# A change to a kernel

A Trainium2 kernel in raw Bass. Each change is traced through the code before it is run; then its result is given, and at the end why.

## The inputs

From the reference program:

~~~python
D_MODEL = 1024
BATCH = 1
SEQ = 512
DEPTH = 1
CHUNK = 64
N_MEM = 256
HEAD_DIM = 64
D_MIX = D_MODEL
FOX_HEADS = D_MIX // 2 // HEAD_DIM
CHK_HEADS = D_MIX // 2 // HEAD_DIM
D_FOX = FOX_HEADS * HEAD_DIM
D_CHK = CHK_HEADS * HEAD_DIM
LEFT_CHUNKS = 8
BAND = (LEFT_CHUNKS + 1) * CHUNK
MAX_REL = 128
N_REL = 2 * MAX_REL + 1
Q_BLOCK = 128
MEM_HEADS = 4
MEM_HEAD_DIM = D_MODEL // MEM_HEADS
D_FF = 4 * D_MODEL
EPS = 1e-6
D_IN = 3 * D_FOX + FOX_HEADS + 3 * D_CHK
D_MIX_2 = D_MODEL
ATT_HEADS = 8
ATT_KV_HEADS = 2
ATT_HEAD_DIM = 64
WINDOW = 128
ATT_BLOCK = 128
GLA_HEADS = 4
GLA_DK = 64
GLA_DV = 128
GLA_GATE_RANK = 16
GLA_TAU = 16.0
GLA_CHUNK = 64
PEER_HEADS = 8
PEER_QDIM = 256
N_KEYS = 128
N_EXPERTS = N_KEYS * N_KEYS
PEER_TOPK = 16
PEER_BLOCK = 128
NORM_EPS = 1e-6
ATT_Q_W = ATT_HEADS * ATT_HEAD_DIM
ATT_KV_W = ATT_KV_HEADS * ATT_HEAD_DIM
GLA_QK_W = GLA_HEADS * GLA_DK
GLA_V_W = GLA_HEADS * GLA_DV
IN_WIDTH = sum(IN_SIZES)
_drawn_inputs = setup_inputs
def setup_inputs(seed=0):
    out = dict(first_inputs(seed))
    for name, value in second_inputs(seed + 1).items():
        if name != "x":
            out[name + "_2"] = value
    return out
def setup_inputs(seed=0):
    import zlib
    import numpy as np
    out = dict(_drawn_inputs(seed))
    spreads = {}
    factors = {'b_ada_2': 6.126,
     'norm1_w_2': 8.0,
     'attn_sinks_2': 8.0,
     'gla_gate_bias_2': 8.0,
     'gla_norm_w_2': 8.0,
     'norm2_w_2': 8.0,
     'peer_wq_2': 7.655,
     'peer_subkeys_2': 7.643,
     'peer_u_2': 8.0,
     'peer_v_2': 7.606,
     'final_norm_w_2': 2.736}
    for name, (base, spread) in spreads.items():
        noise = np.random.default_rng([zlib.crc32(name.encode()), seed]).standard_normal(out[name].shape)
        drawn = base * np.exp(spread * noise) if base else spread * noise
        out[name] = __import__('jax').numpy.asarray(drawn.astype(out[name].dtype))
    for name, factor in factors.items():
        out[name] = (out[name] * factor).astype(out[name].dtype)
    return out
~~~

## The kernel

This version passes the check below. Parts that the changes do not touch are left out, as marked.

~~~python
import math
from contextlib import ExitStack
import numpy as np
import concourse.bass as bass
from concourse import mybir
F32 = mybir.dt.float32
F32R = mybir.dt.float32r
BF16 = mybir.dt.bfloat16
U32 = mybir.dt.uint32
ALU = mybir.AluOpType
ACT = mybir.ActivationFunctionType
AX = mybir.AxisListType
P = 128
TOK = 512
NB = TOK // P
D = 1024
KT = D // P
COLS = 512
HALF = 256
EPS = 1e-6
NEG = -1e30
HEADS = 8
HD = 64
SPAN = 64
MAX_REL = 128
REL_W = TOK + P - 1
MEM = 256
MB = MEM // P
MEM_HEADS = 4
MEM_HD = D // MEM_HEADS
FF_T = 4 * D // P // 2
SWA_HEADS = 8
# ... lines 33 to 37 left out
FADE_SWA, FADE_DVE = 5, 6
# ... lines 39 to 46 left out
RING = 8
# ... lines 48 to 52 left out
W_SLOTS = 3
# ... lines 54 to 57 left out
C_ROUND, G_ROUND = 16, FF_T + 2 * NB
C_CHK, G_CHK = C_IN + 6, G_IN + 12
C_GV, C_AQ, C_GLR, C_AKV, C_GQ, C_GG = (C_IN2 + i for i in (0, 2, 4, 5, 6, 8))
G_GV, G_AQ, G_GLR, G_AK, G_AV, G_GQ, G_GG = (G_IN2 + i for i in (0, 4, 8, 9, 10, 14, 18))
# ... lines 62 to 70 left out
SCALED = [N_MIX, N_Y, N_MEMPRE, N_MEMY, N_FF, N_ATT2]
# ... lines 72 to 86 stand in the diff
        def sb(name, shape, dt=F32):
            return ctx.enter_context(nc.sbuf_tensor(name, shape, dt))
        def sem(name):
            return ctx.enter_context(nc.semaphore(name))
        pair = [ctx.enter_context(nc.psum_tensor(f"bank{2 * i}_{2 * i + 1}", [P, 2 * COLS], F32)) for i in range(4)]
        bank = [pair[i // 2][:, i % 2 * COLS:(i % 2 + 1) * COLS] for i in range(8)]
        X = sb("x_res", [P, NB, D])
        XN = sb("x_norm", [P, NB, D])
        def below(*shapes):
            with ExitStack() as inner:
                return [inner.enter_context(nc.sbuf_tensor(name, shape, dt)) for name, shape, dt in shapes]
        HTH, = below(("h_T_high", [P, KT, TOK], F32R))
        HT = sb("h_T", [P, KT, TOK])
        HTL, = below(("h_T_low", [P, KT, TOK], F32R))
        GATE = sb("gate_rows", [P, 2, D])
# ... lines 102 to 104 left out
        W = sb("weights", [P, W_SLOTS, KT * COLS])
        _, WFL, WFH = below(("mixer_parts", [P, 14848], F32), ("w_forget_low", [P, KT * 72], F32R),
                            ("w_forget_high", [P, KT * 72], F32R))
        FHH, FHL = below(("hidden_high", [P, FF_T, TOK], F32R), ("hidden_low", [P, FF_T, TOK], F32R))
        AREA = sb("area", [P, 16384])
        SCR = sb("scratch", [P, 4096])
        GROW = sb("gain_row", [P, D])
        NWROW = sb("gla_norm_row", [P, COLS])
        ident = sb("ident", [P, P])
        identb = sb("ident_bf", [P, P], BF16)
        ones = sb("ones", [P, P])
        epsc = sb("eps_col", [P, 1])
        onesb = sb("ones_bf", [P, COLS], BF16)
        winb = sb("window_mask", [P, 2 * P], BF16)
        headsel = sb("head_select", [P, HEADS])
        gcol = sb("gain_cols", [P, 7, KT])
        bfcol = sb("forget_bias", [P, 1])
        gbcol = sb("gate_bias", [P, 2])
        bada = sb("b_ada_cols", [P, 48])
        mod = sb("mod_cols", [P, 48])
# ... lines 125 to 134 stand in the diff
        prstd = sb("post_rstd", [P, 3, NB])
        ssy = sb("gla_sum_sq", [P, NB, GLA_HEADS])
        rsy = sb("gla_rstd", [P, NB, GLA_HEADS])
        def area(lo, n, **dims):
            v = AREA[:, lo:lo + n]
            return v.rearrange("p (a b) -> p a b", **dims) if dims else v
        fqT, fkT, cqT, ckT = (area(2048 * i, 2048, b=TOK) for i in range(4))
        wf = area(14848, KT * 72)
# ... lines 143 to 150 stand in the diff
        aqT, akT, av = area(0, 2048, b=TOK), area(2048, 512), area(2560, 512, b=P)
# ... lines 152 to 162 left out
        def query_T(b, i):
# ... lines 164 to 166 left out
                return pqT12[:, i, b - 1, :]
# ... lines 168 to 177 stand in the diff
            return G_CHK <= g < G_CHK + 12 or G_GQ <= g < G_OUT2
# ... lines 179 to 199 left out
        def scr(lo, n, dt=None, **dims):
# ... lines 201 to 238 left out
        proj_done, proj_out = sem("proj_done"), sem("proj_out")
# ... lines 240 to 242 left out
        head_ready, sc_done, mx_ready, p_ready = map(sem, ("head_ready", "sc_done", "mx_ready", "p_ready"))
        pt_done, pt_ready, pv_done, y_done = map(sem, ("pt_done", "pt_ready", "pv_done", "y_done"))
# ... lines 245 to 258 left out
        act_step, dve_step, pool_step = sem("act_step"), sem("dve_step"), sem("pool_step")
        block = ctx.enter_context(nc.Block())
        def columns(name, first, step=1):
# ... lines 262 to 289 left out
        def _(sp):
# ... lines 291 to 298 left out
            sp.dma_start(sinks[:], A["sinks"].partition_broadcast(P)).then_inc(consts_landed, 16)
            rows = 0
            for c in range(C_END):
# ... lines 302 to 307 left out
                sp.dma_start(to, chunks[c]).then_inc(w_landed[c % W_SLOTS], 16)
# ... lines 309 to 315 left out
                if c == C_IN + 5:
                    sp.dma_start(GROW[:], A["gain_rows"][0].partition_broadcast(P)).then_inc(rows_landed, 16)
# ... lines 318 to 331 stand in the diff
                    sp.dma_start(GROW[:], A["gain_rows"][1].partition_broadcast(P)).then_inc(row1_landed, 16)
# ... lines 333 to 357 left out
        def _(pool):
            steps = [0]
            def link(ins):
                steps[0] += 1
                ins.then_inc(pool_step, 1)
                pool.wait_ge(pool_step, steps[0])
            def split(c):
                raw, high, low = split_parts(c)
                pool.wait_ge(w_landed[c % W_SLOTS], 16 * (c // W_SLOTS + 1))
                link(pool.tensor_copy(high, raw))
                pool.tensor_tensor(low, raw, high.bitcast(F32), ALU.subtract).then_inc(w_split, 1)
# ... lines 369 to 407 left out
            def keys(l):
# ... lines 409 to 411 left out
                to, raw, fades = (level_half(t, l, 0) for t in (gk2[:, l % 2], gkT, fade[l]))
                if l < 2:
                    ins = pool.tensor_tensor(gk2[:, l], gkT, fade[l], ALU.mult)
                else:
                    ins = pool.tensor_tensor(to, raw, fades, ALU.mult)
# ... lines 417 to 423 stand in the diff
                k, turn = r % RING, turn_of(b, r)
# ... lines 425 to 430 left out
                if turn > 0:
                    pool.wait_ge(u_free[k], turn)
                index = bass.IndirectOffsetOnAxis(ap=expert[:, b % 2, r:r + 1], axis=0)
                pool.indirect_dma_start(up_slot(b, r), None, A["peer_u"], index).then_inc(u_landed[k], 16)
            def down_row(b, r):
# ... lines 436 to 438 left out
                if turn > 0:
                    pool.wait_ge(v_free[k], turn)
# ... lines 441 to 448 left out
        def _(act):
            steps = [0]
            def link(ins):
                steps[0] += 1
                ins.then_inc(act_step, 1)
                act.wait_ge(act_step, steps[0])
# ... lines 455 to 498 left out
            def evac_post(s, first, following):
                for half in range(2):
                    for b in range(NB):
# ... lines 502 to 513 left out
                        if half == 1:
                            act.wait_ge(proj_out, g + 1)
                            link(act.activation(t, t, ACT.Identity, bias=psq[:, s, b, 0:1]))
                            act.activation(t, t, ACT.Sqrt, scale=1.0 / D, bias=epsc[:]).then_inc(post_ready, 1)
# ... lines 518 to 527 left out
                if following == N_ATT2:
# ... lines 529 to 532 left out
                    turned(N_ATT2, 2, scol[:, 0, :], mod[:, 0:8])
# ... lines 534 to 559 stand in the diff
            act.wait_ge(consts_landed, 112)
            transposed(N_MIX, gcol[:, GC_MIX, :])
            for j in range(4):
                evac(G_IN + j, fqT[:, j, :], scale=HD ** -0.5)
# ... lines 564 to 567 left out
            link(act.activation(fe, fe, ACT.Exp, scale=-1.0))
            act.activation(fe, fe, ACT.Ln, bias=1.0).then_inc(f_log, 1)
            for j in range(4):
# ... lines 571 to 590 stand in the diff
                                   accum_out=ssq[:, i:i + 1]).then_inc(mem_squared, 1)
            def squares_y(b, half):
                i = STATS[N_Y][half] + b
                ins = act.activation(HT[:, 2 * b + half, :], XN[:, b, half * COLS:(half + 1) * COLS], ACT.Square,
                                     accum_out=ssq[:, i:i + 1])
# ... lines 596 to 602 stand in the diff
            for i in range(NB):
                root(STATS[N_Y][0] + i, D // 2)
            for k in range(KT):
# ... lines 606 to 612 stand in the diff
                evac(G_MK[j], mkT[:, j, :], width=MEM)
# ... lines 614 to 620 left out
            for j in range(4, 8):
                evac(G_MK[j], mkT[:, j, :], width=MEM)
            for n in range(2):
                for b in range(MB):
                    evac(G_MV + MB * n + b, mv[:, b, n * COLS:(n + 1) * COLS])
# ... lines 626 to 632 stand in the diff
            act.activation(crow, crow, ACT.Silu).then_inc(c_ready, 1)
            for r in range(2):
# ... lines 635 to 639 left out
                if r == 0:
                    for i in range(2 * NB):
                        act.wait_ge(proj_done, G_FF2 + i + 1)
                        act.copy(XN[:, i % NB, (i // NB) * COLS:(i // NB + 1) * COLS], bank[i][:]).then_inc(proj_out, 1)
# ... lines 644 to 655 left out
            act.activation(fade[0], fade[0], ACT.Ln, bias=1.0).then_inc(z_log, 1)
            for b in range(NB):
                evac(G_AV + b, av[:, b, :], width=P, lo=P)
            def faded(l):
                if l < FADE_DVE:
                    act.wait_ge(fade_in, l + 1)
                    link(act.activation(fade[l], fade[l], ACT.Abs))
                else:
                    m = GLA_HALVES[l]
                    if l == 8:
                        act.wait_ge(gq_ready, 3)
                        act.wait_ge(gk_ready, 3)
                    for j in range(2):
                        for lo in range(0, TOK, 2 * m):
                            ins = act.activation(fade[l][:, j, lo:lo + 2 * m], decay[:, j, lo:lo + 2 * m], ACT.Abs, scale=-1.0,
# ... lines 671 to 691 stand in the diff
                    act.copy(GATE[:, i, half * COLS:(half + 1) * COLS], bank[6 + half][:]).then_inc(gate_ready, 1)
            def quadrants(l, b):
# ... lines 694 to 696 left out
                src = level_scores(NB * l + b)
                to = attd[:, b, :].rearrange("p (i t) -> p i t", i=GLA_HEADS)
# ... lines 699 to 701 left out
            def cross(i):
                act.wait_ge(ga_done, NB * 8 + i + 1)
                act.copy(atto[:, i, :].rearrange("p (i c) -> p i c", i=GLA_HEADS), cross_scores(i)).then_inc(ga_out, 1)
# ... lines 705 to 851 left out
        def _(pe):
# ... lines 853 to 902 left out
            def plain_tok(c, x, b, ps):
                pe.wait_ge(w_landed[c % W_SLOTS], 16 * (c // W_SLOTS + 1))
                for k in range(KT):
                    ins = pe.matmul(ps, x[:, k, b * P:(b + 1) * P], W[:, c % W_SLOTS, k * COLS:(k + 1) * COLS],
# ... lines 907 to 973 stand in the diff
            transposes(N_MIX, XN, NB)
# ... lines 975 to 978 left out
                            k == 0, k == KT - 1)
# ... lines 980 to 997 stand in the diff
            def memory_keys(lo, hi):
                for j in range(lo, hi):
                    w, ps = plain_half(C_MK[j // 2]), begin(G_MK[j])[:, 0:MEM]
                    for k in range(KT):
                        if j == 0:
                            pe.wait_ge(ht_ready, KT * N_MEM + k + 1)
# ... lines 1004 to 1010 stand in the diff
            pe.wait_ge(xn_ready, BLOCKS[N_Y] + 4)
            transposes(N_Y, XN, NB)
# ... lines 1013 to 1028 left out
            pe.wait_ge(xn_ready, BLOCKS[N_MEMPRE] + 4)
# ... lines 1030 to 1037 stand in the diff
                tiles_tok(C_MO + 2 * n, G_MO + NB * n, h, NB, by_block=(n == 1))
# ... lines 1039 to 1105 left out
            pe.wait_ge(proj_out, G_GLR + 1)
            for j in range(2):
                pe.matmul(bank[4 + j][:], up[:, j * P:(j + 1) * P], glrT, start=True, stop=True).then_inc(z_done, 1)
            for b in range(NB):
                w, ps = arrived(C_AKV), begin(G_AV + b)
                for k in range(KT):
                    ins = three(ps[:, 0:HALF], [t[:, k, b * P:(b + 1) * P] for t in h], [t[:, k * HALF:(k + 1) * HALF] for t in w],
# ... lines 1113 to 1126 stand in the diff
            def gate_row(i):
# ... lines 1128 to 1133 left out
            def level_free(n):
# ... lines 1135 to 1137 left out
                elif l < MASKED_DVE:
                    pe.wait_ge(ga_masked, (l - 1) * NB + b + 1)
# ... lines 1140 to 1146 stand in the diff
                    kk, qq = gkT, gqT
# ... lines 1148 to 1206 left out
                def turn(n, rows, first=False, last=False):
                    done = summed.index((b, rows[0]))
                    for i, r in enumerate(rows):
                        pe.wait_ge(wdiag_ready, n * len(rows) + (done + i + 1))
                        pe.wait_ge(v_landed[r % RING], n * 16 + 16 * (turn_of(b, r) + 1))
                        for half in range(2):
                            ins = pe.matmul(bank[half][:], wdiag[:, (done + i) % 4, :], vring[r % RING][:, half * COLS:(half + 1) * COLS],
                                            start=(first and i == 0), stop=(last and i == len(rows) - 1))
                        ins.then_inc(v_free[r % RING], 1)
# ... lines 1216 to 1290 left out
        def _(dve):
            steps = [0]
            def link(ins):
                steps[0] += 1
                ins.then_inc(dve_step, 1)
                dve.wait_ge(dve_step, steps[0])
# ... lines 1297 to 1306 left out
            def split(*cs):
                for c in cs:
                    raw, high, low = split_parts(c)
                    dve.wait_ge(w_landed[c % W_SLOTS], 16 * (c // W_SLOTS + 1))
                    link(dve.tensor_copy(high, raw))
                    dve.tensor_tensor(low, raw, high.bitcast(F32), ALU.subtract).then_inc(w_split_v, 1)
# ... lines 1313 to 1345 left out
            def add_post(s, landed, value, following):
                dve.wait_ge(landed, value)
                for b in range(NB):
# ... lines 1349 to 1357 left out
                    dve.tensor_tensor(X[:, b, :], X[:, b, :], XN[:, b, :], ALU.add).then_inc(x_ready, 1)
# ... lines 1359 to 1368 left out
                reciprocal_root(following, NB - 1)
# ... lines 1370 to 1414 stand in the diff
            def modulate(r):
                dve.wait_ge(ada_landed[r % 3], 16 * (r // 3 + 1))
                dve.tensor_tensor_reduce(out=ada[:, r % 3, :], in0=ada[:, r % 3, :], in1=crow, scale=1.0, scalar=0.0,
                                         op0=ALU.mult, op1=ALU.add, accum_out=mod[:, r:r + 1]).then_inc(ada_used, 1)
# ... lines 1419 to 1424 left out
            link(dve.memset(fr, 1.0))
# ... lines 1426 to 1450 stand in the diff
                link(dve.reciprocal(rstd[:, i:i + 1], ssq[:, i:i + 1]))
                dve.tensor_scalar(MX[:, b, :], MX[:, b, :], rstd[:, i:i + 1], None, ALU.mult).then_inc(xn_ready, 1)
# ... lines 1453 to 1456 left out
            split_T(N_Y, gcol[:, GC_Y, :])
# ... lines 1458 to 1464 stand in the diff
            for i in range(2 * C_ROUND):
                r, j = i // C_ROUND, i % C_ROUND
                if j < FF_T // 2:
                    for t in (2 * j, 2 * j + 1):
                        src = bank[(G_FF1 + G_ROUND * r + t) % 4][:]
                        dve.wait_ge(squared, FF_T * r + t + 1)
                        link(dve.tensor_copy(FHH[:, t, :], src))
                        dve.tensor_tensor(FHL[:, t, :], src, FHH[:, t, :].bitcast(F32), ALU.subtract).then_inc(proj_out, 1)
# ... lines 1473 to 1499 left out
            def fading(l):
                m = GLA_HALVES[l]
                src = decay.rearrange("p j (g r) -> p j g r", r=2 * m)
                dst = fade[l].rearrange("p j (g r) -> p j g r", r=2 * m)
                for j in range(2):
                    ins = dve.tensor_tensor(dst[:, j], src[:, j], src[:, j, :, m - 1:m].broadcast_to(src[:, j].shape), ALU.subtract)
                ins.then_inc(fade_in, 1)
            def queries(l):
                dve.wait_ge(fade_out, l + 1)
                if l >= 2:
                    dve.wait_ge(ga_done, NB * l)
                to, raw, fades = (level_half(t, l, 1) for t in (gq2[:, l % 2], gqT, fade[l]))
                if l < 2:
                    ins = dve.tensor_tensor(gq2[:, l], gqT, fade[l], ALU.mult)
# ... lines 1514 to 1537 stand in the diff
                if b == 0 and l >= 2:
                    queries(l)
# ... lines 1540 to 1542 left out
                mask, to = levelmask[:, l:l + 1, :], attd[:, b, :].rearrange("p (i t) -> p i t", i=GLA_HEADS)
# ... lines 1544 to 1551 left out
            def mixer_norm(b):
                dve.wait_ge(go_sq, b + 1)
                dve.tensor_reduce(ssy[:, b, :], masked[:, b, :].rearrange("p (h e) -> p h e", h=GLA_HEADS), AX.X, ALU.add).then_inc(go_ss, 1)
# ... lines 1555 to 1752 left out
def column(v, width=P):
# ... lines 1754 to 1775 left out
    ak, av, gq, gk, gv, gg, glr = np.split(w_in_2[:, 512:], np.cumsum([128, 128, 256, 256, 512, 512]), axis=1)
# ... lines 1777 to 1807 left out
~~~

## The check

Each version is built for the chip and then run in the instruction-level simulator with its race detector on. The run must end, and the outputs must be finite and agree with the reference within bounds. A version can fail by a data race, a semaphore race, a deadlock, NaN or inf, wrong values, a read of memory that it has not written, or a refusal by the build. The simulator fills memory that was never written with NaN and refuses most reads of bytes that still belong to an earlier tile.

## Change 1, to the kernel above

~~~diff
--- before.py
+++ after.py
@@ -72,15 +72,17 @@
 STATS = {N_MIX: 0, N_Y: (6, 10), N_MEM: 4, N_MEMPRE: 14, N_FF: 18, N_ATT2: 22, N_PEER: 26}
 BLOCKS = {N_MIX: 0, N_MEM: 4, N_Y: 6, N_MEMPRE: 10, N_FF: 14, N_ATT2: 18, N_PEER: 22}
 (GC_MIX, GC_Y, GC_MEMKV, GC_MEMPRE, GC_FF, GC_ATT2, GC_PEER) = range(7)
-U_FOX, U_CHK, U_MEM, U_SWA, U_END = 0, 32, 64, 80, 112
-def unit(u):
-    if u < U_CHK:
-        return "fox", u // NB, u % NB, (u % NB + 1) * P
-    if u < U_MEM:
-        return "chk", (u - U_CHK) // NB, u % NB, (u % NB + 1) * P
-    if u < U_SWA:
-        return "mem", (u - U_MEM) // NB, u % NB, MEM
-    return "swa", (u - U_SWA) // NB, u % NB, (P if u % NB == 0 else 2 * P)
+S_FOX, S_CHK, S_MEM, S_SWA, S_END = 0, 16, 32, 40, 56
+def heads_of(s):
+    b = s % NB
+    if s < S_MEM:
+        first = 2 * ((s - (S_CHK if s >= S_CHK else S_FOX)) // NB)
+        return ("chk" if s >= S_CHK else "fox"), (first, first + 1), b, (b + 1) * P
+    if s < S_SWA:
+        first = 2 * ((s - S_MEM) // NB)
+        return "mem", (first, first + 1), b, MEM
+    first = (s - S_SWA) // NB
+    return "swa", (first, first + SWA_HEADS // 2), b, (P if b == 0 else 2 * P)
 def build(nc, A, out):
     ctx = ExitStack()
     with ctx:
@@ -125,10 +127,10 @@
         scol = sb("scale_cols", [P, 2, KT])
         sinks = sb("sinks", [P, SWA_HEADS])
         up = sb("gate_up", [GLA_RANK, 2 * P])
-        nmax = sb("neg_max", [P, U_END])
-        rsum = sb("row_sum", [P, U_END])
-        rinv = sb("row_inv", [P, U_END])
-        skx = sb("sink_exp", [P, U_END])
+        nmax = sb("neg_max", [P, 2 * S_END])
+        rsum = sb("row_sum", [P, 2 * S_END])
+        rinv = sb("row_inv", [P, 2 * S_END])
+        skx = sb("sink_exp", [P, 2 * S_END])
         ssq = sb("sum_sq", [P, 40])
         rstd = sb("rstd", [P, 40])
         psq = sb("post_sum_sq", [P, 3, NB, 2])
@@ -143,8 +145,8 @@
         fv, cv = area(8192, 2048, b=COLS), area(10240, 2048, b=COLS)
         cpos = AREA[:, 12288:12544].bitcast(BF16)
         cneg = AREA[:, 12544:12800].bitcast(BF16)
-        cposh = [AREA[:, 12800 + 256 * i:13056 + 256 * i].bitcast(BF16) for i in range(2)]
-        cnegh = [AREA[:, 13312 + 256 * i:13568 + 256 * i].bitcast(BF16) for i in range(2)]
+        clow = AREA[:, 12800:13056].bitcast(BF16)
+        selones = AREA[:, 15872:16384].bitcast(BF16).rearrange("p (h c) -> p h c", h=HEADS)
         relb = area(13824, 2048, b=COLS)
         MX, memT = area(0, 2048, b=D), area(2048, 2048, b=MEM)
         mkT, mv, mqT = area(4096, 2048, b=MEM), area(6144, 2048, b=D), area(8192, 4096, b=TOK)
@@ -168,10 +170,16 @@
             return pqT3a[:, i, :] if i < 4 else pqT3[:, i - 4, :]
         subT = W[:, 1, 2048:4096].rearrange("p (a b) -> p a b", b=N_KEYS)
         left = NWROW[:].rearrange("p (a b) -> p a b", b=N_KEYS)
-        prob, probT, biased = (SCR[:, lo:lo + n].rearrange("p (a b) -> p a b", b=COLS)
-                               for lo, n in ((0, 2048), (2048, 1024), (3072, 1024)))
-        def score_bank(u):
-            return bank[(2, 7)[u % 2]] if u < U_CHK or u >= U_SWA else bank[(0, 1, 2, 7)[u % 4]]
+        prob = SCR[:, 0:2048].rearrange("p (a b) -> p a b", b=COLS)
+        def turned_probs(s):
+            lo, width = (2048 + 1024 * (s % 2), COLS) if s < S_MEM else (2048 + 512 * (s % 2), HALF)
+            return SCR[:, lo:lo + 2 * width].rearrange("p (a b) -> p a b", b=width)
+        def score_pair(s):
+            if s >= S_SWA:
+                t, lo = pair[1], HALF * (s % 2)
+            else:
+                t, lo = (pair[1] if s < S_CHK else pair[(s + 1) % 2]), 0
+            return t.rearrange("p (i c) -> p i c", i=2)[:, :, lo:lo + heads_of(s)[3]]
         def turn_bank(b, i):
             return bank[(4, 2, 4, 6)[b] + i]
         def woven_proj(g):
@@ -318,14 +326,14 @@
                     for i in range(4):
                         sp.dma_start(NWROW[:, i * P:(i + 1) * P], A["gla_norm"].partition_broadcast(P)).then_inc(rows_landed, 16)
                 if c == C_OUT:
-                    sp.wait_ge(sc_done, U_CHK)
+                    sp.wait_ge(sc_done, 2 * S_CHK)
                     sp.dma_start(MX, A["mem"]).then_inc(mem_landed, 16)
                 if c in (C_OUT - 2, C_OUT):
                     for h in range(4) if c < C_OUT else range(4, HEADS):
                         if h == 2:
                             sp.wait_ge(f_done, 1)
                         if h >= 4:
-                            sp.wait_ge(mx_ready, U_CHK + NB * (h - 3))
+                            sp.wait_ge(mx_ready, 2 * (S_CHK + NB * (h // 2 - 1)))
                         sp.dma_start(relb[:, h % 4, :], bass.AP(A["rel"].tensor, h * REL_W, [[1, P], [1, TOK]])).then_inc(rel_landed[h % 4], 16)
                 if c == C_MO:
                     sp.wait_ge(x_ready, NB)
@@ -417,7 +425,7 @@
                 ins.then_inc(gk_ready, 1)
             for l in range(len(GLA_HALVES)):
                 keys(l)
-            pool.wait_ge(y_done, U_END)
+            pool.wait_ge(y_done, S_END)
             pool.wait_ge(go_ready, NB)
             pool.iota(iota, [[1, CAND]], 0, 0, allow_small_or_imprecise_dtypes=True).then_inc(claimed, 1)
             def up_row(b, r):
@@ -534,26 +542,31 @@
                     normed(following, NB - 1)
                     turned(N_ATT2, 3, scol[:, 0, :], mod[:, 0:8])
             def attention(lo, hi, woven=None):
-                for u in range(lo, hi + 4):
-                    v = u - 4
-                    if v >= lo:
-                        n = unit(v)[3]
+                def exponential(s, i):
+                    kind, heads, b, n = heads_of(s)
+                    u = 2 * s + i
+                    act.wait_ge(mx_ready, u + 1)
+                    if i == 0 and s - 2 >= lo:
+                        act.wait_ge(pt_done, s - 1)
+                    if kind == "swa":
+                        act.activation(skx[:, u:u + 1], sinks[:, heads[i]:heads[i] + 1], ACT.Exp, bias=nmax[:, u:u + 1])
+                    act.activation(prob[:, u % 4, 0:n], score_pair(s)[:, i, :], ACT.Exp, bias=nmax[:, u:u + 1],
+                                   accum_out=rsum[:, u:u + 1]).then_inc(p_ready, 1)
+                for s in range(lo, hi + 2):
+                    if s < hi:
+                        exponential(s, 0)
+                    v = s - 1
+                    if lo <= v < hi:
+                        n = heads_of(v)[3]
                         act.wait_ge(pt_done, v + 1)
                         if v - 2 >= lo:
                             act.wait_ge(pv_done, v - 1)
-                        act.copy(probT[:, v % 2, 0:n], bank[3 + v % 2][:, 0:n]).then_inc(pt_ready, 1)
+                        src = pair[2].rearrange("p (i c) -> p i c", i=2)[:, :, 0:n]
+                        act.copy(turned_probs(v)[:, :, 0:n], src).then_inc(pt_ready, 1)
+                    if s < hi:
+                        exponential(s, 1)
                     if woven is not None:
-                        woven(u)
-                    if u < hi:
-                        kind, h, b, n = unit(u)
-                        src = biased[:, u % 2, 0:n] if kind == "chk" else score_bank(u)[:, 0:n]
-                        act.wait_ge(mx_ready, u + 1)
-                        if u - 4 >= lo:
-                            act.wait_ge(pt_done, u - 3)
-                        if kind == "swa":
-                            act.activation(skx[:, u:u + 1], sinks[:, h:h + 1], ACT.Exp, bias=nmax[:, u:u + 1])
-                        act.activation(prob[:, u % 4, 0:n], src, ACT.Exp, bias=nmax[:, u:u + 1],
-                                       accum_out=rsum[:, u:u + 1]).then_inc(p_ready, 1)
+                        woven(s)
             act.wait_ge(eps_ready, 1)
             for b in range(NB):
                 squares(N_MIX, b)
@@ -571,20 +584,20 @@
                 evac(G_IN + 4 + j, fkT[:, j, :])
             for b in range(NB):
                 evac(G_IN + 8 + b, fv[:, b, :])
-            def chunk_projections(u):
-                n = u // 2 - 1
-                if u % 2 == 0 and 0 <= n < 4:
+            def chunk_projections(s):
+                n = s - 1
+                if 0 <= n < 4:
                     evac(G_CHK + n, cqT[:, n, :], scale=HD ** -0.5)
-                elif u % 2 == 0 and 4 <= n < 8:
+                elif 4 <= n < 8:
                     evac(G_CHK + n, ckT[:, n - 4, :])
-                elif u % 4 == 0 and 8 <= n < 16:
+                elif 8 <= n < 16 and n % 2:
                     evac(G_CHK + 8 + (n - 9) // 2, cv[:, (n - 9) // 2, :])
-                if u % 4 == 0 and U_CHK + 8 <= u <= U_CHK + 20:
-                    if u == U_CHK + 8:
-                        act.wait_ge(y_done, U_CHK)
-                    squares_y((u - U_CHK - 8) // 4, 0)
-                if u in (U_CHK + 22, U_CHK + 24):
-                    b = (u - U_CHK - 22) // 2
+                if s % 2 == 0 and S_CHK + 4 <= s <= S_CHK + 10:
+                    if s == S_CHK + 4:
+                        act.wait_ge(y_done, S_CHK)
+                    squares_y((s - S_CHK - 4) // 2, 0)
+                if s in (S_CHK + 11, S_CHK + 12):
+                    b = s - S_CHK - 11
                     i = STATS[N_MEM] + b
                     act.wait_ge(mem_landed, 16)
                     act.activation(AREA[:, 2048 + D * b:2048 + D * (b + 1)], MX[:, b, :], ACT.Square,
@@ -596,7 +609,7 @@
                 if half == 1:
                     link(ins)
                     root(i, D // 2)
-            attention(U_FOX, U_MEM, chunk_projections)
+            attention(S_FOX, S_MEM, chunk_projections)
             act.wait_ge(mem_squared, MB)
             for i in range(MB):
                 root(STATS[N_MEM] + i, D)
@@ -606,7 +619,7 @@
                 act.wait_ge(tp_done, KT * N_MEM + k + 1)
                 act.activation(memT[:, k, :], bank[4 + k % 4][:, 0:MEM], ACT.Copy,
                                scale=gcol[:, GC_MEMKV, k:k + 1]).then_inc(ht_ready, 1)
-            act.wait_ge(y_done, U_MEM)
+            act.wait_ge(y_done, S_MEM)
             for b in range(NB):
                 squares_y(b, 1)
             for j in range(4):
@@ -626,7 +639,7 @@
             transposed(N_MEMPRE, gcol[:, GC_MEMPRE, :])
             for j in range(8):
                 evac(G_MQ + j, mqT[:, j, :], scale=MEM_HD ** -0.5)
-            attention(U_MEM, U_SWA)
+            attention(S_MEM, S_SWA)
             transposed(N_MEMY, None)
             evac_post(1, G_MO, N_FF)
             act.wait_ge(c_landed, 16)
@@ -671,21 +684,21 @@
                                                  bias=decay[:, j, lo + m - 1:lo + m])
                     link(ins)
                 act.activation(fade[l], fade[l], ACT.Exp, scale=-1.0 / GLA_TAU).then_inc(fade_out, 1)
-            def gate_projections(u):
-                l = (u - U_SWA - 2) // 4
-                if (u - U_SWA) % 4 == 2 and 0 <= l < FADE_SWA:
-                    faded(l)
-                n = (u - U_SWA) // 2 - 1
-                if (u - U_SWA) % 2 == 0 and 0 <= n < 2:
+            def gate_projections(s):
+                r = s - S_SWA
+                if r % 2 == 1 and r // 2 < FADE_SWA:
+                    faded(r // 2)
+                n = r - 1
+                if 0 <= n < 2:
                     evac(G_GQ + n, gqT[:, n, :], scale=HD ** -0.5)
-                elif (u - U_SWA) % 2 == 0 and 2 <= n < 4:
+                elif 2 <= n < 4:
                     evac(G_GQ + n, gkT[:, n - 2, :])
-                elif (u - U_SWA) % 4 == 0 and U_SWA + 12 <= u <= U_SWA + 24:
-                    b = (u - U_SWA) // 4 - 3
+                elif r % 2 == 0 and 6 <= r <= 12:
+                    b = r // 2 - 3
                     act.wait_ge(proj_done, G_GG + b + 1)
                     act.activation(gg[:, b, :], proj_bank(G_GG + b)[:], ACT.Silu).then_inc(proj_out, 1)
-            attention(U_SWA, U_END, gate_projections)
-            act.wait_ge(pv_done, U_END)
+            attention(S_SWA, S_END, gate_projections)
+            act.wait_ge(pv_done, S_END)
             def gate_row(i):
                 for half in range(2):
                     act.wait_ge(gate_done, 2 * i + half + 1)
@@ -907,67 +920,74 @@
                                     start=(k == 0), stop=(k == KT - 1))
                 return ins
             def attention(lo, hi, woven=None):
-                def scores(u):
-                    kind, h, b, n = unit(u)
-                    ps = score_bank(u)[:, 0:n]
-                    if kind in ("fox", "swa"):
-                        if u - 2 >= lo:
-                            pe.wait_ge(p_ready, u - 1)
-                    elif u - 4 >= lo:
-                        pe.wait_ge(p_ready, u - 3)
+                def scores(s):
+                    kind, heads, b, n = heads_of(s)
+                    ps = score_pair(s)
+                    if s == S_CHK + 1:
+                        pe.wait_ge(proj_out, G_CHK + 12)
+                    before = s - 1 if s <= S_CHK else s - 2
+                    if before >= lo:
+                        pe.wait_ge(p_ready, 2 * (before + 1))
                     q = slice(b * P, (b + 1) * P)
-                    if kind == "fox":
-                        r = slice((h % 2) * HD, (h % 2 + 1) * HD)
-                        pe.wait_ge(head_ready, h + 1)
-                        pe.matmul(ps, fqT[r, h // 2, q], fkT[r, h // 2, 0:n], start=True, stop=False)
-                        pe.matmul(ps, cposh[h % 2][0:72, q], onesb[0:72, 0:n], start=False, stop=False)
-                        pe.matmul(ps, onesb[0:72, 0:P], cnegh[h % 2][0:72, 0:n], start=False, stop=False)
-                        ins = pe.matmul(score_bank(u)[:, n - P:n], identb[:], winb[:, P:2 * P], start=False, stop=True)
-                    elif kind == "chk":
-                        r = slice((h % 2) * HD, (h % 2 + 1) * HD)
-                        ins = pe.matmul(ps, cqT[r, h // 2, q], ckT[r, h // 2, 0:n], start=True, stop=True)
-                    elif kind == "mem":
-                        for c in range(2):
-                            ins = pe.matmul(ps, mqT[:, 2 * h + c, q], mkT[:, 2 * h + c, :], start=(c == 0), stop=(c == 1))
-                    else:
-                        r = slice((h // 4) * HD, (h // 4 + 1) * HD)
-                        pe.matmul(ps, aqT[r, h % 4, q], akT[r, (b + 1) * P - n:(b + 1) * P], start=True, stop=False)
-                        ins = pe.matmul(ps, identb[:], winb[:, 2 * P - n:2 * P], start=False, stop=True)
-                    ins.then_inc(sc_done, 1)
-                def turn(u):
-                    n = unit(u)[3]
-                    pe.wait_ge(p_ready, u + 1)
-                    if u - 2 >= lo:
-                        pe.wait_ge(pt_ready, u - 1)
-                    for j in range(n // P):
-                        ins = pe.transpose(bank[3 + u % 2][:, j * P:(j + 1) * P], prob[:, u % 4, j * P:(j + 1) * P], ident[:])
+                    if kind == "mem":
+                        for i, h in enumerate(heads):
+                            for c in range(2):
+                                ins = pe.matmul(ps[:, i, :], mqT[:, 2 * h + c, q], mkT[:, 2 * h + c, :], start=(c == 0), stop=(c == 1))
+                            ins.then_inc(sc_done, 1)
+                        return
+                    for i, h in enumerate(heads):
+                        r = slice(i * HD, (i + 1) * HD)
+                        if kind == "fox":
+                            pe.matmul(ps[:, i, :], fqT[r, h // 2, q], fkT[r, h // 2, 0:n], start=True, stop=False)
+                        elif kind == "chk":
+                            pe.matmul(ps[:, i, :], cqT[r, h // 2, q], ckT[r, h // 2, 0:n], start=True, stop=True).then_inc(sc_done, 1)
+                        else:
+                            pe.matmul(ps[:, i, :], aqT[r, heads[0], q], akT[r, (b + 1) * P - n:(b + 1) * P], start=True, stop=False)
+                    for i, h in enumerate(heads):
+                        if kind == "fox":
+                            blocks = ps[:, i, :].rearrange("p (j c) -> p j c", c=P)
+                            pe.matmul(blocks, cpos[0:72, q], selones[0:72, h:h + 1, :].broadcast_to([72, n // P, P]), start=False, stop=False)
+                            pe.matmul(ps[:, i, :], selones[0:72, h, :], cneg[0:72, 0:n], start=False, stop=False)
+                            pe.matmul(ps[:, i, n - P:n], identb[:], winb[:, P:2 * P], start=False, stop=True).then_inc(sc_done, 1)
+                        elif kind == "swa":
+                            pe.matmul(ps[:, i, :], identb[:], winb[:, 2 * P - n:2 * P], start=False, stop=True).then_inc(sc_done, 1)
+                def turn(s):
+                    n = heads_of(s)[3]
+                    pe.wait_ge(p_ready, 2 * s + 2)
+                    if s - 1 >= lo:
+                        pe.wait_ge(pt_ready, s)
+                    for i in range(2):
+                        for j in range(n // P):
+                            ins = pe.transpose(bank[4 + i][:, j * P:(j + 1) * P], prob[:, (2 * s + i) % 4, j * P:(j + 1) * P], ident[:])
                     ins.then_inc(pt_done, 1)
-                def mix(u):
-                    kind, h, b, n = unit(u)
-                    pe.wait_ge(pt_ready, u + 1)
-                    if u - 2 >= lo:
-                        pe.wait_ge(y_done, u - 1)
-                    for j in range(n // P):
-                        if kind == "fox":
-                            v = fv[:, j, h * HD:(h + 1) * HD]
-                        elif kind == "chk":
-                            v = cv[:, j, h * HD:(h + 1) * HD]
-                        elif kind == "mem":
-                            v = mv[:, j, h * MEM_HD:(h + 1) * MEM_HD]
-                        else:
-                            v = av[:, b + 1 - n // P + j, (h // 4) * HD:(h // 4 + 1) * HD]
-                        ins = pe.matmul(bank[5 + u % 2][:, 0:v.shape[-1]], probT[:, u % 2, j * P:(j + 1) * P], v,
-                                        start=(j == 0), stop=(j == n // P - 1))
+                def mix(s):
+                    kind, heads, b, n = heads_of(s)
+                    pe.wait_ge(pt_ready, s + 1)
+                    if s - 2 >= lo:
+                        pe.wait_ge(y_done, s - 1)
+                    w = MEM_HD if kind == "mem" else HD
+                    for i, h in enumerate(heads):
+                        for j in range(n // P):
+                            if kind == "fox":
+                                v = fv[:, j, h * HD:(h + 1) * HD]
+                            elif kind == "chk":
+                                v = cv[:, j, h * HD:(h + 1) * HD]
+                            elif kind == "mem":
+                                v = mv[:, j, h * MEM_HD:(h + 1) * MEM_HD]
+                            else:
+                                v = av[:, b + 1 - n // P + j, i * HD:(i + 1) * HD]
+                            ins = pe.matmul(bank[6 + s % 2][:, i * w:(i + 1) * w], turned_probs(s)[:, i, j * P:(j + 1) * P], v,
+                                            start=(j == 0), stop=(j == n // P - 1))
                     ins.then_inc(pv_done, 1)
-                for u in range(lo, hi + 4):
-                    if u < hi:
-                        scores(u)
-                    if lo <= u - 3 < hi:
-                        turn(u - 3)
-                    if u - 4 >= lo:
-                        mix(u - 4)
+                for s in range(lo, hi + 2):
+                    if s < hi:
+                        scores(s)
+                    if lo <= s - 2:
+                        mix(s - 2)
+                    if lo <= s - 1 < hi:
+                        turn(s - 1)
                     if woven is not None:
-                        woven(u)
+                        woven(s)
             h = (HTH, HTL)
             pe.wait_ge(ident_ready, 1)
             pe.wait_ge(xn_ready, BLOCKS[N_MIX] + 4)
@@ -980,18 +1000,16 @@
             ins.then_inc(f_done, 1)
             tiles_T(C_IN + 2, G_IN + 4, h, 4, TOK)
             tiles_tok(C_IN + 4, G_IN + 8, h, NB)
-            def chunk_projections(u):
-                n = (u - 1) // 2
-                if u % 2 and n < 8:
+            def chunk_projections(n):
+                if n < 8:
                     tile_T(C_CHK + n // 2, G_CHK + n, h, n % 2 * P, P, TOK)
-                elif u % 2 and n < 16:
+                elif n < 16:
                     tok_half(C_CHK + 4, G_CHK + 8, h, (n - 8) // 2, n % 2, NB)
-                elif u == U_CHK:
-                    pe.wait_ge(proj_out, G_CHK + 12)
             pe.wait_ge(proj_out, G_CHK)
+            pe.wait_ge(head_ready, 1)
             pe.wait_ge(f_log, 1)
             pe.wait_ge(masks_ready, 1)
-            attention(U_FOX, U_MEM, chunk_projections)
+            attention(S_FOX, S_MEM, chunk_projections)
             def plain_half(c):
                 pe.wait_ge(w_landed[c % W_SLOTS], 16 * (c // W_SLOTS + 1))
                 return W[:, c % W_SLOTS, 0:KT * HALF]
@@ -1004,7 +1022,7 @@
                         at = k * HALF + j % 2 * P
                         ins = pe.matmul(ps, w[:, at:at + P], memT[:, k, :], start=(k == 0), stop=(k == KT - 1))
                     ins.then_inc(proj_done, 1)
-            pe.wait_ge(y_done, U_MEM)
+            pe.wait_ge(y_done, S_MEM)
             pe.wait_ge(xn_ready, BLOCKS[N_MEM] + MB)
             transposes(N_MEM, MX, MB)
             memory_keys(0, 4)
@@ -1030,8 +1048,8 @@
             transposes(N_MEMPRE, XN, NB)
             tiles_T(C_MQ, G_MQ, h, 8, TOK, wait=KT * N_MEMPRE)
             pe.wait_ge(proj_out, G_MO)
-            attention(U_MEM, U_SWA)
-            pe.wait_ge(y_done, U_SWA)
+            attention(S_MEM, S_SWA)
+            pe.wait_ge(y_done, S_SWA)
             transposes(N_MEMY, XN, NB)
             pe.wait_ge(ht_ready, KT * (N_MEMY + 1))
             for n in range(2):
@@ -1113,14 +1131,14 @@
                                 k == 0, k == KT - 1)
                 ins.then_inc(proj_done, 1)
             pe.wait_ge(proj_out, G_GQ)
-            def gate_projections(u):
-                n = (u - U_SWA - 1) // 2
-                if (u - U_SWA) % 2 and n < 4:
+            def gate_projections(s):
+                n = s - S_SWA
+                if n < 4:
                     tile_T(C_GQ + n // 2, G_GQ + n, h, n % 2 * P, P, TOK)
-                elif (u - U_SWA) % 2 and n < 12:
+                elif n < 12:
                     tok_half(C_GG, G_GG, h, (n - 4) // 2, n % 2, NB)
             pe.wait_ge(z_log, 1)
-            attention(U_SWA, U_END, gate_projections)
+            attention(S_SWA, S_END, gate_projections)
             def part(k, q, ki, qi, h):
                 r = slice((h % 2) * HD, (h % 2 + 1) * HD)
                 return k[r, h // 2, ki * P:(ki + 1) * P], q[r, h // 2, qi * P:(qi + 1) * P]
@@ -1140,7 +1158,7 @@
                 else:
                     pe.wait_ge(ga_copied, (l - MASKED_DVE) * NB + b + 1)
             pe.wait_ge(proj_out, G_OUT2)
-            pe.wait_ge(y_done, U_END)
+            pe.wait_ge(y_done, S_END)
             for n in range(8 * NB):
                 l, b = n // NB, n % NB
                 if l == 0:
@@ -1370,45 +1388,47 @@
                 if s == 2:
                     split_turned(2)
                     split_turned(3)
-            def head_decays(h):
-                dve.tensor_scalar(cposh[h % 2][0:72, :], cpos[0:72, :], headsel[0:72, h:h + 1], None, ALU.mult)
-                dve.tensor_scalar(cnegh[h % 2][0:72, :], cneg[0:72, :], headsel[0:72, h:h + 1], None, ALU.mult).then_inc(head_ready, 1)
             def attention(lo, hi, woven=None):
-                for u in range(lo, hi + 4):
+                for s in range(lo, hi + 2):
                     if woven is not None:
-                        woven(u)
-                    if u < hi:
-                        kind, h, b, n = unit(u)
-                        dve.wait_ge(sc_done, u + 1)
-                        src, mx = score_bank(u)[:, 0:n], nmax[:, u:u + 1]
-                        if kind == "chk":
-                            if b == 0:
+                        woven(s)
+                    if s < hi:
+                        kind, heads, b, n = heads_of(s)
+                        if kind == "chk" and b == 0:
+                            first = heads[0] % 4
+                            for h in heads:
                                 dve.wait_ge(rel_landed[h % 4], 16 * (h // 4 + 1))
-                                link(dve.memset(relb[0:SPAN, h % 4, 0:SPAN], NEG))
-                            if u - 2 >= lo:
-                                dve.wait_ge(p_ready, u - 1)
-                            link(dve.tensor_tensor_reduce(out=biased[:, u % 2, 0:n], in0=src, in1=relb[:, h % 4, n - 1::-1],
-                                                          scale=1.0, scalar=-3e38, op0=ALU.add, op1=ALU.max, accum_out=mx))
-                            dve.tensor_scalar(mx, mx, -1.0, None, ALU.mult).then_inc(mx_ready, 1)
-                        elif kind == "swa":
-                            link(dve.tensor_reduce(mx, src, AX.X, ALU.max))
-                            dve.tensor_scalar(mx, mx, sinks[:, h:h + 1], -1.0, ALU.max, ALU.mult).then_inc(mx_ready, 1)
-                        else:
-                            dve.tensor_reduce(mx, src, AX.X, ALU.max, negate=True).then_inc(mx_ready, 1)
-                        if kind == "fox" and b == 0 and 1 <= h < HEADS - 1:
-                            head_decays(h + 1)
-                    v = u - 4
+                            link(dve.memset(relb[0:SPAN, first:first + 2, 0:SPAN], NEG))
+                        for i, h in enumerate(heads):
+                            u = 2 * s + i
+                            dve.wait_ge(sc_done, u + 1)
+                            src, mx = score_pair(s)[:, i, :], nmax[:, u:u + 1]
+                            if kind == "chk":
+                                link(dve.tensor_tensor_reduce(out=src, in0=src, in1=relb[:, h % 4, n - 1::-1],
+                                                              scale=1.0, scalar=-3e38, op0=ALU.add, op1=ALU.max, accum_out=mx))
+                                dve.tensor_scalar(mx, mx, -1.0, None, ALU.mult).then_inc(mx_ready, 1)
+                            elif kind == "swa":
+                                link(dve.tensor_reduce(mx, src, AX.X, ALU.max))
+                                dve.tensor_scalar(mx, mx, sinks[:, h:h + 1], -1.0, ALU.max, ALU.mult).then_inc(mx_ready, 1)
+                            else:
+                                dve.tensor_reduce(mx, src, AX.X, ALU.max, negate=True).then_inc(mx_ready, 1)
+                    v = s - 2
                     if v >= lo:
-                        kind, h, b, n = unit(v)
-                        dve.wait_ge(p_ready, v + 1)
+                        kind, heads, b, n = heads_of(v)
+                        both = slice(2 * v, 2 * v + 2)
+                        dve.wait_ge(p_ready, 2 * v + 2)
                         if kind == "swa":
-                            link(dve.tensor_tensor(rsum[:, v:v + 1], rsum[:, v:v + 1], skx[:, v:v + 1], ALU.add))
-                        link(dve.reciprocal(rinv[:, v:v + 1], rsum[:, v:v + 1]))
+                            link(dve.tensor_tensor(rsum[:, both], rsum[:, both], skx[:, both], ALU.add))
+                        link(dve.reciprocal(rinv[:, both], rsum[:, both]))
                         dve.wait_ge(pv_done, v + 1)
                         w = MEM_HD if kind == "mem" else HD
-                        at = h * w + (COLS if kind == "chk" else 0)
-                        dve.tensor_scalar(XN[:, b, at:at + w], bank[5 + v % 2][:, 0:w], rinv[:, v:v + 1], None,
-                                          ALU.mult).then_inc(y_done, 1)
+                        if kind == "swa":
+                            to = XN[:, b, 0:COLS].rearrange("p (i c) -> p i c", i=2)[:, :, heads[0] * HD:(heads[0] + 1) * HD]
+                        else:
+                            at = heads[0] * w + (COLS if kind == "chk" else 0)
+                            to = XN[:, b, at:at + 2 * w].rearrange("p (i c) -> p i c", i=2)
+                        dve.tensor_tensor(to, bank[6 + v % 2][:, 0:2 * w].rearrange("p (i c) -> p i c", i=2),
+                                          rinv[:, both, None].broadcast_to([P, 2, w]), ALU.mult).then_inc(y_done, 1)
             normed(N_MIX)
             split_T(N_MIX, gcol[:, GC_MIX, :])
             split(*(C_IN + i for i in (3, 5)))
@@ -1426,25 +1446,26 @@
             link(dve.tensor_tensor_scan(fc, fe, fz, 0.0, ALU.mult, ALU.add))
             for part in range(3):
                 rows = slice(32 * part, 32 * part + HEADS)
-                low = cposh[0][0:72, :]
+                low = clow[0:72, :]
                 link(dve.tensor_copy(low, fc))
                 dve.tensor_copy(cpos[rows, :], low[rows, :])
                 dve.tensor_scalar(cneg[rows, :], low[rows, :], -1.0, None, ALU.mult)
                 link(dve.tensor_tensor(fr, fc, low, ALU.subtract))
                 link(dve.tensor_copy(fc, fr))
-            head_decays(0)
-            head_decays(1)
+            for h in range(HEADS):
+                ins = dve.tensor_scalar(selones[:, h, :], onesb[:, 0:P], headsel[:, h:h + 1], None, ALU.mult)
+            ins.then_inc(head_ready, 1)
             split(C_CHK + 1)
-            def chunk_splits(u):
-                if u == 7 or u == 17:
-                    split(C_CHK + (3 if u == 7 else 5))
+            def chunk_splits(s):
+                if s == 3 or s == 8:
+                    split(C_CHK + (3 if s == 3 else 5))
             def norm_y(b, half):
                 i = STATS[N_Y][half] + b
                 y = XN[:, b, half * COLS:(half + 1) * COLS]
                 dve.wait_ge(ss_ready, i + 1)
                 link(dve.reciprocal(rstd[:, i:i + 1], ssq[:, i:i + 1]))
                 return dve.tensor_scalar(y, y, rstd[:, i:i + 1], None, ALU.mult)
-            attention(U_FOX, U_MEM, chunk_splits)
+            attention(S_FOX, S_MEM, chunk_splits)
             for b in range(MB):
                 i = STATS[N_MEM] + b
                 dve.wait_ge(ss_ready, i + 1)
@@ -1458,7 +1479,7 @@
             add_post(0, rows_landed, 80, N_MEMPRE)
             split_T(N_MEMPRE, gcol[:, GC_MEMPRE, :])
             split(C_MQ + 1, C_MQ + 3)
-            attention(U_MEM, U_SWA)
+            attention(S_MEM, S_SWA)
             split_T(N_MEMY)
             split(C_MO + 3)
             add_post(1, row1_landed, 16, N_FF)
@@ -1514,24 +1535,24 @@
                 else:
                     ins = dve.tensor_tensor(to, raw, fades, ALU.mult)
                 ins.then_inc(gq_ready, 1)
-            def gate_rows(u):
-                l = (u - U_SWA - 1) // 4
-                if (u - U_SWA) % 4 == 1 and l < FADE_SWA:
-                    fading(l)
-                if u in (U_SWA + 29, U_SWA + 31):
+            def gate_rows(s):
+                r = s - S_SWA
+                if r % 2 == 0 and r // 2 < FADE_SWA:
+                    fading(r // 2)
+                if r in (14, 15):
                     dve.wait_ge(proj_done, G_OUT2)
-                    queries((u - U_SWA - 29) // 2)
-                if u in (U_SWA + 20, U_SWA + 27):
-                    i = (u - U_SWA - 20) // 7
+                    queries(r - 14)
+                if r in (10, 13):
+                    i = (r - 10) // 3
                     for k in range(KT):
                         at = 16 + 24 * i + k
                         ins = dve.tensor_scalar(diag[i][:, k * P:(k + 1) * P], ident[:], mod[:, at:at + 1], None, ALU.mult)
                     ins.then_inc(diag_ready, 1)
-                if (u - U_SWA) % 4 == 2 and U_SWA + 18 <= u <= U_SWA + 30:
-                    b = (u - U_SWA - 18) // 4
+                if r % 2 == 1 and 9 <= r <= 15:
+                    b = (r - 9) // 2
                     dve.wait_ge(proj_out, G_GG + b + 1)
                     dve.tensor_tensor(gg[:, b, :], gg[:, b, :], NWROW[:], ALU.mult).then_inc(gg_ready, 1)
-            attention(U_SWA, U_END, gate_rows)
+            attention(S_SWA, S_END, gate_rows)
             dve.wait_ge(level_ready, 1)
             for n in range(MASKED_DVE * NB):
                 l, b = n // NB, n % NB
~~~

### Trace

1. Hunks in order.
- `unit(u)` becomes `heads_of(s)`: 56 steps of two heads; `S_CHK, S_MEM, S_SWA, S_END = 16, 32, 40, 56`.
- `nmax/rsum/rinv/skx` stay 112 columns wide.
- `cposh/cnegh` go; `clow` at AREA 12800:13056, `selones` at AREA 15872:16384 (bf16 [P, 8, 128]).
- `prob` at SCR 0:2048; `turned_probs` in SCR from 2048; `biased` goes; `score_pair` uses `pair[1]` (banks 2, 3) or `pair[0]` (banks 0, 1).
- SP: `sc_done` and `mx_ready` waits before the `MX` and `relb` loads.
- Pool: `y_done` wait at `S_END`.
- ACT `attention`: two exponentials a step, one copy out of `pair[2]` (banks 4, 5); woven indices; `y_done`, `pv_done` counts.
- PE `attention`: scores per pair, transposes into banks 4, 5, mix into bank 6 + s % 2; woven indices; one `head_ready` wait.
- DVE `attention`: chk bias added in place in PSUM, paired normalising; `selones` built once; woven indices.

2. Counts. `sc_done`, `mx_ready`, `p_ready` rise twice a step, `pt_done`, `pt_ready`, `pv_done`, `y_done` once. `2 * S_CHK` = 32 is all fox scores, equal to the old `U_CHK`. For `relb` with h = 4, 5 the wait is 2·(16 + 4·1) = 40, the end of steps 16..19, which read `relb[:, 0:2]`. For h = 6, 7 it is 48, the end of steps 20..23. DVE needs these loads at s = 24 and 28, so no cycle forms.

3. `selones` overlap. `relb = area(13824, 2048)` ends at 15872, where `selones` begins, and AREA ends at 16384. `wf` covers 14848:15424. No overlap among the printed areas; where `fe`, `fc`, `fr` live is left out. All 128 partitions are written from `onesb[:, 0:P]` and `headsel[:, h:h + 1]`, but only rows 0:72 are read by the matmuls. The writers of `headsel` and `onesb` are left out, so whether rows 72:128 are initialised cannot be shown. PE reads after `pe.wait_ge(head_ready, 1)`, which follows the linked loop that writes `cpos` and `cneg`.

4. Score banks, fox. Every fox step uses `pair[1]`. `before = s - 1` waits `p_ready >= 2s`, both exponentials of s − 1; those followed DVE's reads through `mx_ready`. At s = 16 `pair[(17) % 2]` is `pair[1]` and `before` = 15: covered. At s = 17 `pair[0]` is taken, which the woven projections presumably occupy; `pe.wait_ge(proj_out, G_CHK + 12)` guards it. ACT evacuates G_CHK + 11 at n = 15, s = 16, after `exponential(16, 1)`, and needs only PE's woven(15). No cycle. From s = 18, `before = s - 2` names the same pair.

5. Row tiles. Head i = 0 uses rows 0:64 into bank 2 and head i = 1 rows 64:128 into bank 3. The Trainium skill, "PSUM — Partial Sum Buffer", warns that different row tiles must not write one bank at once; here they write different banks. Accumulation: each head of a step has its own bank, so neither head's `start=True` clears the bits of the other head's group.

6. Score banks, swa. `t, lo = pair[1], HALF * (s % 2)` and the view `[:, :, lo:lo + n]` put head i in bank 2 + i for every swa step. Even s takes columns 0:n, odd s columns 256:256 + n. Steps s and s + 1 therefore share banks 2 and 3 at disjoint columns. Does PE wait for step s's readers before writing step s + 1?
- s = 40: `before` = 38 < lo, no wait. Banks 2, 3, columns 0:128; `sc_done` reaches 81, 82.
- PE loop at s = 40: `mix(38)` and `turn(39)` are skipped; woven issues `tile_T`.
- s = 41: `before = s - 2` = 39 < lo = 40, no wait. Matmuls write banks 2, 3, columns 256:512, all 128 partitions.
- DVE, after `sc_done >= 81`, reads bank 2 columns 0:128 with `tensor_reduce`; ACT, after `mx_ready >= 81`, reads the same with `Exp`, and bank 3 after 82.
- Between scores(40) and scores(41) PE has only the waits inside `tile_T`, whose lines are left out. ACT's first woven evac, G_GQ + 0, comes at r = 1, and PE already waited `proj_out >= G_GQ` before the loop, so `proj_out` cannot carry ACT's step-40 reads.
- Middle trip, s = 45: the wait is `p_ready >= 2·44` = 88, step 43. Yet `turn(s - 1)` in the previous iteration matters: iteration 44 runs `turn(43)`, waiting `p_ready >= 88`, again step 43. Nothing in front of scores(45) waits for `p_ready >= 90`, so step 44's reads of banks 2, 3 stay unordered against it.
- Last trip, s = 55: wait 108, while step 54's reads end at 110.
The Trainium skill, "PSUM — Partial Sum Buffer", states that a TensorE write and a ScalarE or VectorE read in one bank and quadrant collide even at disjoint columns. The old code alternated banks 2 and 7 with a wait two units back. The new code keeps the two-back wait but alternates halves of the same banks. This is an unordered bank conflict on every swa step after the first.

7. DVE against ACT on score banks. DVE reads bank 2 + i for head i and ACT follows by `mx_ready`; DVE on head 1 runs beside ACT on head 0 in a different bank. In swa, DVE reading step s + 1 in bank 2 waits only for `sc_done` and `pv_done >= s - 1`, so it is also unordered against ACT's step-s reads of those banks: the same fault from a second side.

8. Transposes and copies. `turn(s)` waits `pt_ready >= s` (copy of s − 1 out of banks 4, 5). ACT's copy waits `pt_done >= v + 1` and `pv_done >= v - 1` for the `turned_probs` slot. `prob` slot u % 4 is reused two steps on, guarded by `pt_done >= s - 1` at i = 0, which also precedes i = 1. Cycle check: `exponential(s, 0)` needs scores(s), issued before `turn(s - 1)`; `turn(s - 1)` needs `exponential(s - 1, 1)` from the earlier ACT trip. It proceeds. Phase entries into banks 4, 5 rest on `f_log`, `z_log` and `proj_out` waits before each `attention`; `z_done` wrote banks 4, 5 and `z_log` follows their reading.

9. Mix. Both heads share bank 6 + s % 2, groups one after the other; head 1's `start=True` clears bits, not head 0's finished data. For mem, 2·256 fills the bank exactly. Reuse waits `y_done >= s - 1`. The swa target `(i c)` with c = 256 puts head `first + 4` at column 256 + first·64, matching h·64.

10. Legality. The chk `tensor_tensor_reduce` has one PSUM input and an fp32 PSUM output, which is allowed; the final `tensor_tensor` also has one. On the step-0 moving operand `selones[...].broadcast_to([72, n // P, P])` and a two-bank ACT read, the printed lines show no refusal; the output stays within one bank per matmul.

11. Weighing. Fox, chk and mem steps are ordered on the printed lines. The swa steps place PE writes in banks 2 and 3 with no wait on the previous step's DVE and ACT reads, on every schedule, first at s = 41. A refusal of the broadcast operand or an unwritten `headsel` row is possible but rests on unseen lines. The forecast is a data race, a PSUM bank conflict in the swa attention.

Verdict before the run: it fails with a data race (chance of passing: 22 in 100).

### Result

The version failed with a data race.

~~~text
PsumBankConflict: PSUM bank conflict (core 0): DVE READ(bank2_3) and the earlier PE WRITE(bank2_3) both use PSUM bank 2, partitions 0-31, and nothing orders them: the earlier instruction is PE instruction #4041 and engine DVE is only synchronized with PE instructions through #4013.
Prior Instruction I-11936 :  PE Matmult out=[dt.float32@bank2_3_set+256:[[1024, 128], [1, 256]]] in=[dt.bfloat16@window_mask_set:[[256, 128], [1, 256]], dt.bfloat16@ident_bf_set:[[128, 128], [1, 128]]] start_tensor_calc=False stop_tensor_calc=True tile_size=(128, 128) tile_position=(0, 0)  update:S[sc_done]++1
Current Instruction I-15403 : DVE TensorReduce wait:S[sc_done]>=81 out=[dt.float32@neg_max_set+80:[[112, 128], [1, 1]]] in=[dt.float32@bank2_3_set:[[1024, 128], [1, 128]]] op=AluOpType.max axis=AxisListType.X  update:S[dve_step]++1
~~~

## Trying a fix

Step 6 found this fault: PE #4041 is scores(41), writing bank 2 at column 256, while DVE, released by sc_done 81, reads step 40 there (neg_max column 80). A repair must make `before` name s - 1 throughout swa; fox has it, chk and mem alternate pairs.

~~~diff
--- before.py
+++ after.py
@@ -926,5 +926,5 @@
                     if s == S_CHK + 1:
                         pe.wait_ge(proj_out, G_CHK + 12)
-                    before = s - 1 if s <= S_CHK else s - 2
+                    before = s - 1 if s <= S_CHK or s >= S_SWA else s - 2
                     if before >= lo:
                         pe.wait_ge(p_ready, 2 * (before + 1))
~~~

From s = 41, PE waits p_ready >= 2 * s, which both exponentials of s - 1 supply after DVE's reads, so banks 2 and 3 are free. No cycle appears: exponential(s - 1, 1) needs turn(s - 2), issued one PE trip earlier, and the woven ACT and DVE work needs only earlier trips. A pass is expected; the main risk is a hidden conflict in the retimed woven work or the left-out code after attention. Chance of passing: 80 in 100.

The patched version passed the check.

The run confirms that `before` = s - 1 in swa orders PE after the last readers of banks 2 and 3, and the check finds no later fault; the patched version was not run on a chip. This cures the fault. It gives up overlap of one step's scores with the previous step's exponentials, so the column halves in `score_pair` are no longer needed. Free banks for alternate swa steps in `score_pair`, if there are any, would be another mend, so "must" in the try is too strict; which banks the woven projections hold is left out. The try's claim that no cycle appears rests in part on left-out lines, such as `tile_T`; the run settles it for the check.

## Why change 1 failed

The deciding rule comes from the Trainium skill, "PSUM — Partial Sum Buffer": two engines on one bank and quadrant collide even at disjoint columns. By that page a run on a chip goes wrong when the accesses overlap in time: status 1004 and mostly wrong read data (not run). Before the change `score_bank` alternated `bank[2]` and `bank[7]` in swa, so a wait two units back named the bank's last readers.

The trace in hindsight. Step 6 decided it; its counts 88, 108 and 110 hold.

Step 3, "No overlap among the printed areas", is false as worded: `wf` (14848:15424) lies inside `relb` (13824:15872), guarded by `sp.wait_ge(f_done, 1)`. The step also passed over `WFH`: if `below` lays its tensors over `AREA`, as the 14848-column `mixer_parts` filler suggests, `WFH` covers 15424:16000 and overlaps the start of `selones`; the patched version keeps that layout and passes.

Step 7, "waits only for `sc_done` and `pv_done >= s - 1`", omits `p_ready >= 2s - 2`; step s ends at 2s + 2, so the finding stands. The patched version removes that side too: DVE's `sc_done` wait for step s + 1 now follows PE's wait for ACT's step-s reads.

The patched version keeps `selones` and the broadcast operand, which settles the doubts of steps 3 and 10 for the check. Step 4 guessed the woven projections' banks; step 6 leaned on left-out `tile_T`.

To carry over. When a change double-buffers PSUM by column halves instead of whole banks, map each step to its bank and quadrants and check that the accesses of any two engines there are ordered, reads against reads included. A two-back wait is enough by itself only if adjacent steps use different banks or quadrants.
